# Residual block: dilated attention, spatial gating, memory attention, and final normalization

A Trainium2 kernel in Tile, and a series of changes to it. Each change is traced through the code, then its result is given.

Passes a, b, c and g project the input with hi/lo float32r splits and leave queries, keys, values, gates and branch outputs in DRAM. The attention part walks 16 units (8 heads by 2 halves) of 12 groups each: slot n loads values for group n+3, scores group n+2, exponentiates n+1, transposes n and runs `pv` for n-1. PE, ACT and DVE keep the written order there (`ORDERED`), while `nc.sync` DMAs and GpSimd work are placed by their dependences and by free slots. `Output.beside(n)` prepares the output phase next to the last slots, with n counted back from the end of the groups. `run` then multiplies the three branches by `w_out` in 16 rounds of 256 rows, adds the residual and normalizes.

## The inputs

The reference program's inputs, by name, type and shape:

~~~text
x: float32 [1, 4096, 1024]
mem: float32 [1, 256, 1024]
norm_g: float32 [1, 1024]
mem_norm_g: float32 [1, 1024]
w_in: float32 [1, 1024, 4608]
sg_ln_g: float32 [1, 512]
sg_ln_b: float32 [1, 512]
sg_w: float32 [1, 8, 128, 128]
sg_b: float32 [1, 8, 128]
w_mem_kv: float32 [1, 1024, 1024]
w_out: float32 [1, 1536, 1024]
rel_bias: float32 [32, 8]
final_norm_g: float32 [1024]
~~~

## The kernel

This version passes the check below. Parts that the changes do not touch are left out, as marked.

~~~python
import math
from contextlib import ExitStack
import numpy as np
import concourse.bass as bass
import concourse.tile as tile
from concourse import mybir
from concourse.masks import make_identity
F32 = mybir.dt.float32
F32R = mybir.dt.float32r
AF = mybir.ActivationFunctionType
ALU = mybir.AluOpType
AX = mybir.AxisListType
PSUM = bass.MemoryType.PSUM
DRAM = bass.MemoryType.DRAM
S = 4096
D = 1024
KT = 8
P = 128
TT = 512
NT = S // TT
NR = 16
NI = 256
HI = 128
NH = 8
HD = 64
CFG = (1, 4, 16)
EPS = 1e-6
NEG = -1e30
RL = 384
def f(ap):
    return ap.bitcast(F32)
def cls4(t):
    return t.rearrange("p (u a s) -> p a u s", a=4, s=16)
def cls16(t):
    return t.rearrange("p (u a s) -> p a u s", a=16, s=4)
ORDERED = {mybir.EngineType.PE, mybir.EngineType.Activation, mybir.EngineType.DVE}
class Builder:
    def __init__(self, ctx, tc, a):
        self.ctx, self.tc, self.nc, self.a = ctx, tc, tc.nc, a
        nc = self.nc
        self.const = ctx.enter_context(tc.tile_pool(name="const", bufs=1))
        self.dram = ctx.enter_context(tc.tile_pool(name="dram", bufs=1, space=DRAM))
        c = self.const
        self.ident = c.tile([P, P], F32, name="ident")
        make_identity(nc, self.ident)
        self.mhalf = c.tile([P, 8], F32, name="mhalf")
        nc.gpsimd.memset(self.mhalf, -1.0)
        nc.scalar.activation(self.mhalf, self.mhalf, AF.Copy, scale=0.5)
        self.g_in = c.tile([P, KT], F32, name="g_in")
        nc.sync.dma_start(self.g_in, a["norm_gT"])
        self.g_q = c.tile([P, KT], F32, name="g_q")
        nc.vector.tensor_scalar_mul(self.g_q, self.g_in, HD ** -0.5)
        self.g_mem = c.tile([P, KT], F32, name="g_mem")
        nc.sync.dma_start(self.g_mem, a["mem_norm_gT"])
        self.rs_x = c.tile([P, S // P], F32, name="rs_x")
        self.rs_m = c.tile([P, 2], F32, name="rs_m")
        def dt(name, shape):
            t = self.dram.tile(shape, F32, name=name)
            setattr(self, name, t)
# ... lines 60 to 69 left out
        dt("ymT", [512, S])
        dt("GT", [512, S])
        dt("oD", [3 * 512, S])
        dt("mD", [3, NH, S])
# ... lines 74 to 77 left out
    def after(self, inst, prev):
        if prev is not None:
            self.tc.add_manual_dep(inst.ins, prev.ins.name, mybir.DependencyInfo(mybir.DependencyClass.NoSync, mybir.DependencyReason.DATA),
                                   reason="order")
    def rsqrt(self, out, ss, n, pool):
        nc = self.nc
        w = ss.shape[1]
        t = pool.tile([P, 8], F32, name="rsq_t", tag="rsq_t", bufs=2)
        nc.vector.tensor_scalar(t[:, :w], ss, 1.0 / n, EPS, ALU.mult, ALU.add)
        nc.gpsimd.tensor_tensor(out, t[:, :w], self.mhalf[:, :w], ALU.pow)
    def bias_tables(self, p, pp):
        nc, a = self.nc, self.a
        rb = p.tile([33, NH], F32, name="rb", bufs=1)
        nc.sync.dma_start(rb[:32], a["rel_bias"])
        nc.gpsimd.memset(rb[32:33], NEG)
        for c in range(3):
            oh = p.tile([33, RL], F32, name="oh", bufs=2)
            nc.sync.dma_start(oh, a["onehot"][:, c, :])
            yield
            ps = pp.tile([P, 512], F32, name="btps", tag="misc", bufs=1)
            nc.tensor.matmul(ps[:NH, :RL], rb, oh, start=True, stop=True)
            rows = p.tile([NH, RL], F32, name="rows", bufs=2)
# ... lines 100 to 102 left out
        for i in range(3 * NH + 2):
            yield
            if i < 3 * NH:
                c, h = divmod(i, NH)
                raws[i] = p.tile([P, 256], F32, name="btraw", bufs=3)
# ... lines 108 to 113 left out
                elif c == 1:
                    for u in range(8):
                        nc.sync.dma_start(raws[i][16 * u:16 * u + 16],
                                          bass.AP(src.tensor, src.offset + 16 * u, [[1, 4], [4, 4], [1, 256]]))
                else:
                    nc.sync.dma_start(raws[i], bass.AP(src.tensor, src.offset, [[1, P], [1, 256]]))
            if i >= 2:
                c, h = divmod(i - 2, NH)
                nr = NR // CFG[c]
                tab = p.tile([P, 256], F32, name="bttab", bufs=2)
                rev = raws.pop(i - 2)[:, ::-1]
                ni = 4 if nr > 1 else P
                if c == 0:
                    for u in range(4):
                        nc.vector.tensor_copy(
                            tab[:, u * 64:(u + 1) * 64].rearrange("p (a b i) -> p a b i", a=4, b=4),
                            rev[:, u * 64:(u + 1) * 64].rearrange("p (i b a) -> p a b i", a=4, b=4))
                else:
                    nc.vector.tensor_copy(tab.rearrange("p (u r i) -> p u r i", r=nr, i=ni),
                                          rev.rearrange("p (u i r) -> p u r i", r=nr, i=ni))
                nc.sync.dma_start(self.tabD[h, :, c * 256:(c + 1) * 256], tab)
    def load_w_kt(self, i, src, g, kt):
        nc = self.nc
        pool = self.px if i == 0 else self.pw
        raw = self.px.tile([P, 512], F32, name="raw", tag="raw", bufs=5)
        nc.sync.dma_start(raw, src[kt * P:(kt + 1) * P, :])
        h = pool.tile([P, 512], F32R, name="wh", tag="wh%d" % i, bufs=8)
        lo = pool.tile([P, 512], F32R, name="wl", tag="wl%d" % i, bufs=8)
        nc.scalar.activation(h, raw, AF.Copy, scale=g[:, kt:kt + 1])
        nc.vector.scalar_tensor_tensor(lo, raw, g[:, kt:kt + 1], f(h), ALU.mult, ALU.subtract)
        return h, lo
    def load_w(self, i, src, g):
        hl = [self.load_w_kt(i, src, g, kt) for kt in range(KT)]
        return [x[0] for x in hl], [x[1] for x in hl]
    def w_in(self, c):
        return self.a["w_in"][:, c:c + 512]
    def load_x_kt(self, src, kt, n=TT):
        nc = self.nc
        raw = self.px.tile([P, 512], F32, name="raw", tag="raw", bufs=5)
        nc.sync.dma_start(raw[:, :n], src[kt * P:(kt + 1) * P, :])
        h = self.px.tile([P, TT], F32R, name="xh", tag="xh", bufs=10)
        lo = self.px.tile([P, TT], F32R, name="xl", tag="xl", bufs=10)
        nc.scalar.copy(h[:, :n], raw[:, :n])
        nc.vector.tensor_sub(lo[:, :n], raw[:, :n], f(h[:, :n]))
        return h, lo
    def load_x(self, src, n=TT):
        hl = [self.load_x_kt(src, kt, n) for kt in range(KT)]
        return [x[0] for x in hl], [x[1] for x in hl]
    def mm3(self, out, pairs):
        nc = self.nc
        n = len(pairs)
        for i, ((lh, ll), (rh, rl)) in enumerate(pairs):
            nc.tensor.matmul(out, lh, rh, start=i == 0, stop=False)
            nc.tensor.matmul(out, lh, rl, start=False, stop=False)
            nc.tensor.matmul(out, ll, rh, start=False, stop=i == n - 1)
    def proj_T(self, ps, W, X, cb, n=TT):
        c = slice(cb * P, (cb + 1) * P)
        self.mm3(ps[:, :n], [((W[0][k][:, c], W[1][k][:, c]), (X[0][k][:, :n], X[1][k][:, :n])) for k in range(KT)])
    def proj_N(self, ps, W, X, st):
        c = slice(st * P, (st + 1) * P)
        self.mm3(ps, [((X[0][k][:, c], X[1][k][:, c]), (W[0][k], W[1][k])) for k in range(KT)])
    def split(self, pool, src, shape, tag, bufs, scale=None):
        nc = self.nc
        h = pool.tile(shape, F32R, name=tag + "h", tag=tag + "h", bufs=bufs)
        lo = pool.tile(shape, F32R, name=tag + "l", tag=tag + "l", bufs=bufs)
        nc.scalar.copy(h, src)
        nc.vector.tensor_sub(lo, src, f(h))
        return h, lo
    def proj_T_outer(self, pss, W, X, cbs, mid=None):
        for k in range(KT):
            for ps, cb in zip(pss, cbs):
                c = slice(cb * P, (cb + 1) * P)
                for i, (l, r) in enumerate(((W[0][k][:, c], X[0][k]), (W[0][k][:, c], X[1][k]), (W[1][k][:, c], X[0][k]))):
                    self.nc.tensor.matmul(ps, l, r, start=k == 0 and i == 0, stop=k == KT - 1 and i == 2,
                                          skip_group_check=True)
    def load_mem(self, i):
        nc = self.nc
        raw = self.px.tile([P, 2, 256], F32, name="raw", tag="raw", bufs=5)
        nc.sync.dma_start(raw, self.a["memT"][2 * i * P:(2 * i + 2) * P, :].rearrange("(e p) t -> p e t", p=P))
        h = self.px.tile([P, 2, 256], F32R, name="xh", tag="xh", bufs=10)
        lo = self.px.tile([P, 2, 256], F32R, name="xl", tag="xl", bufs=10)
        nc.scalar.copy(h, raw)
        nc.vector.tensor_sub(lo, raw, f(h))
        return [(h[:, e], lo[:, e]) for e in range(2)]
    def pass_a(self):
        nc, tc, a = self.nc, self.tc, self.a
        with tc.tile_pool(name="pa", bufs=2, reuse_waits="tile") as p, \
                tc.tile_pool(name="ppa", bufs=2, space=PSUM, reuse_waits="tile") as pp:
            def acc():
                return pp.tile([P, 512], F32, name="acc", tag="acc", bufs=7)
            def values(T, X, rs):
                for j in range(4):
                    ps = acc()
                    self.proj_N(ps, self.Wv, X, j)
                    t = p.tile([P, TT], F32, name="t")
                    nc.vector.tensor_scalar_mul(t, ps, rs[:, j:j + 1])
                    nc.sync.dma_start(self.v1[T * TT + j * P:T * TT + (j + 1) * P, :], t)
                    for v, n in ((self.v4, 4), (self.v16, 16)):
                        for k in range(2):
                            U = 8 * T + 2 * j + k
                            nc.gpsimd.dma_start(bass.AP(v.tensor, v.offset + U * 64 // n * 512, [[S // n * 512, n], [512, 64 // n], [1, 512]]),
                                                t[k * HD:(k + 1) * HD])
            def mem_rstd():
                ss = p.tile([P, 4], F32, name="ss")
                for j in range(2):
                    self.sumsq(p, ss, j, a["mem"][j * P:(j + 1) * P, :])
                self.rsqrt(self.rs_m, ss[:, :2], D, p)
            bt = self.bias_tables(p, pp)
            for T in range(NT):
# ... lines 223 to 227 left out
                else:
                    X = self.load_x(xs)
                ss = p.tile([P, 4], F32, name="ss")
# ... lines 231 to 239 left out
                rsb = self.bcast(p, pp.tile([P, 512], F32, name="pr", tag="misc", bufs=1), rs, 4)
# ... lines 241 to 248 left out
                for W, done, dh, dl in ((Wq, pq, self.qH, self.qL), (Wk, pk, self.kH, self.kL)):
                    for cb in range(4):
                        if done and cb < len(done):
                            ps = done[cb]
                        else:
                            ps = acc()
                            self.proj_T(ps, W, X, cb)
                        t = p.tile([P, TT], F32, name="t")
                        nc.vector.tensor_mul(t, ps, rsb)
                        rows = slice(cb * P, (cb + 1) * P)
                        h, lo = self.split(p, t, [P, TT], "qk", 2)
                        nc.sync.dma_start(dh[rows, ts_], f(h))
                        nc.sync.dma_start(dl[rows, ts_], f(lo))
# ... lines 262 to 267 left out
    def sumsq(self, p, ss, j, src):
        xn = p.tile([P, D], F32, name="xn")
        self.nc.sync.dma_start(xn, src)
        self.nc.scalar.activation(xn, xn, AF.Square, accum_out=ss[:, j:j + 1])
    def bcast(self, p, pr, rs, n):
        for j in range(n):
            self.nc.tensor.matmul(pr[:, j * P:(j + 1) * P], rs[:, j:j + 1].broadcast_to([P, P]), self.ident,
                                  start=True, stop=True)
        rsb = p.tile([P, TT], F32, name="rsb", bufs=2)
        self.nc.scalar.copy(rsb[:, :n * P], pr[:, :n * P])
        return rsb
    def pass_b(self):
        nc, tc, a = self.nc, self.tc, self.a
        w_in = a["w_in"]
        with tc.tile_pool(name="pb", bufs=1, reuse_waits="tile") as p, tc.tile_pool(name="ppb", bufs=2, space=PSUM, reuse_waits="tile") as pp:
            rsn = self.rs_x
            raw = p.tile([P, 8, P], F32, name="sgraw", tag="u")
            nc.sync.dma_start(raw, a["sg_wT"])
            sw = self.split(p, raw, [P, 8, P], "sgw", 1)
            sgb = p.tile([P, 8], F32, name="sgb")
            nc.sync.dma_start(sgb, a["sg_bT"])
            lng = p.tile([P, 512], F32, name="lng")
            nc.sync.dma_start(lng, a["sg_ln_g"].broadcast_to([P, 512]))
            lnb = p.tile([P, 512], F32, name="lnb")
            nc.sync.dma_start(lnb, a["sg_ln_b"].broadcast_to([P, 512]))
            W = {0: self.Wvv}
            for T in range(NT):
                if T == NT - 1:
                    self.order.enter_context(tc.manual_schedule(engines=ORDERED))
                X = self.load_x(a["xT_s"][:, T * TT:(T + 1) * TT])
                vvh = p.tile([P, 4, 512], F32R, name="vvh")
                vvl = p.tile([P, 4, 512], F32R, name="vvl")
                u = p.tile([P, 4, 512], F32, name="u", tag="u")
                for j in range(4):
                    rs = rsn[:, 4 * T + j:4 * T + j + 1]
                    ps = pp.tile([P, 512], F32, name="acc", tag="acc", bufs=4)
                    self.proj_N(ps, W[0], X, j)
                    t = p.tile([P, 512], F32, name="t", tag="t1", bufs=3)
                    nc.scalar.activation(t, ps, AF.Gelu_apprx_tanh, scale=rs)
                    st = p.tile([P, 6], F32, name="st", bufs=2)
                    nc.vector.bn_stats(st, t)
                    mv = p.tile([P, 2], F32, name="mv", bufs=2)
                    nc.vector.bn_aggr(mv, st)
                    rv = p.tile([P, 1], F32, name="rv", bufs=2)
# ... lines 312 to 322 left out
                for j in range(4):
                    rs = rsn[:, 4 * T + j:4 * T + j + 1]
                    ps = pp.tile([P, 512], F32, name="acc", tag="acc", bufs=4)
# ... lines 326 to 329 left out
                for j in range(4):
                    rs = rsn[:, 4 * T + j:4 * T + j + 1]
                    ps = pp.tile([P, 512], F32, name="acc", tag="acc", bufs=4)
                    self.proj_N(ps, W[2], X, j)
                    t = p.tile([P, 512], F32, name="t", tag="t1", bufs=3)
# ... lines 335 to 338 left out
                for g2 in range(4):
                    pm = pp.tile([P, 2, 256], F32, name="pm", bufs=4)
# ... lines 341 to 348 left out
    def pass_c(self, env):
        nc, tc, a = self.nc, self.tc, self.a
        sc = 128 ** -0.5
        with tc.tile_pool(name="pc", bufs=1, reuse_waits="tile") as p, \
                tc.tile_pool(name="ppc", bufs=2, space=PSUM, reuse_waits="tile") as pp:
            kmh = p.tile([P, 4, 256], F32R, name="kmh")
            kml = p.tile([P, 4, 256], F32R, name="kml")
            vmh = p.tile([P, 2, 512], F32R, name="vmh")
            vml = p.tile([P, 2, 512], F32R, name="vml")
            def block(W, X, cb, rsb):
                ps = pp.tile([P, 512], F32, name="acc", tag="acc", bufs=3)
                self.proj_T(ps, W, X, cb)
                t = p.tile([P, TT], F32, name="t", bufs=2)
                nc.vector.tensor_mul(t, ps, rsb)
                return t
            def scores(m, q):
                prs = []
                for s2 in range(2):
                    ps = pp.tile([P, 2, 256], F32, name="s", tag="s", bufs=2)
# ... lines 368 to 370 left out
                    mx = p.tile([P, 2], F32, name="mx", bufs=2)
                    nc.vector.tensor_reduce(mx, ps, AX.X, ALU.max)
                    nc.vector.tensor_scalar_mul(mx, mx, -sc)
                    pr = p.tile([P, 2, 256], F32, name="pr", bufs=3)
                    l = p.tile([P, 2], F32, name="l", bufs=2)
# ... lines 376 to 383 left out
            def transposes(prs):
                pts = []
                for mt in range(2):
                    pt = pp.tile([P, 512], F32, name="pt", tag="pt", bufs=2)
                    for s in range(4):
                        nc.tensor.transpose(pt[:, s * P:(s + 1) * P], prs[s // 2][:, s % 2, mt * P:(mt + 1) * P], self.ident)
                    pts.append(self.split(p, pt, [P, 512], "pt", 2))
                return pts
            def values(m, pts, sil, ts_):
                rows = slice(m * P, (m + 1) * P)
                om = pp.tile([P, 512], F32, name="om", bufs=1)
                self.mm3(om, [((vmh[:, mt, rows], vml[:, mt, rows]), pts[mt]) for mt in range(2)])
                y = p.tile([P, TT], F32, name="y", bufs=2)
                nc.vector.tensor_mul(y, om, sil)
                nc.sync.dma_start(self.ymT[rows, ts_], y)
            def acc(m=0):
                return pp.tile([P, 512], F32, name="acc", tag="acc", bufs=3)
            X = self.mem
# ... lines 402 to 411 left out
            for j in range(2):
                t = p.tile([P, TT], F32, name="t", bufs=2)
# ... lines 414 to 425 left out
            for m in range(4):
                t = p.tile([P, TT], F32, name="t", bufs=2)
# ... lines 428 to 432 left out
            for T in range(NT):
                ts_ = slice(T * TT, (T + 1) * TT)
                X = self.load_x(a["xT_s"][:, ts_])
                rsb = p.tile([P, TT], F32, name="rsb", bufs=2)
                nc.sync.dma_start(rsb, self.rD[:, ts_].broadcast_to([P, TT]))
                for m in range(4):
                    q = self.split(p, block(self.Wqm, X, m, rsb), [P, TT], "qm", 2)
                    if step[0]:
                        m_, prs, sil, w = step[0]
                        step[1] = m_, transposes(prs), sil, w
                    t = block(Wgm, X, m, rsb)
                    sil = p.tile([P, TT], F32, name="sil", bufs=3)
# ... lines 445 to 456 left out
    def pass_g(self, env):
        nc, a = self.nc, self.a
        X = self.load_x(a["xT_s"][:, :TT])
        for T in range(NT):
            ts_ = slice(T * TT, (T + 1) * TT)
            p, hl = None, []
            for m in range(4):
                if p is not env["p"]:
                    p = env["p"]
                    rsb = p.tile([P, TT], F32, name="rsb", bufs=2)
                    nc.sync.dma_start(rsb, self.rD[:, ts_].broadcast_to([P, TT]))
                if T < NT - 1:
                    ps = env["acc"](m)
                    self.proj_T(ps, self.Wga, X, m)
                else:
                    if m == 0:
                        pss = [env["acc"](i) for i in range(4)]
# ... lines 474 to 487 left out
                t = p.tile([P, TT], F32, name="t", bufs=env["t"])
                nc.vector.tensor_mul(t, ps, rsb)
                nc.scalar.activation(t, t, AF.Silu)
                (nc.scalar if T == NT - 1 else nc.sync).dma_start(self.GT[m * P:(m + 1) * P, ts_], t)
                yield
            X = [x[0] for x in hl], [x[1] for x in hl]
    def attention(self, gates, env, right):
        nc, tc, a = self.nc, self.tc, self.a
        LEAD = 2
        units = [(h, half) for h in range(NH) for half in range(2)]
        with tc.tile_pool(name="te", bufs=1, reuse_waits="tile") as te, \
                tc.tile_pool(name="td", bufs=1, reuse_waits="tile") as td, \
                tc.tile_pool(name="atp", bufs=2, space=PSUM, reuse_waits="tile") as pp, ExitStack() as late, ExitStack() as mid:
# ... lines 501 to 503 left out
            def groups(half):
                out = []
                for c, d in enumerate(CFG):
                    w = P * d // NR
                    for g in range(4):
                        blks = []
                        for jj in range(4):
                            if c == 0:
                                cls, J = 0, 16 * half + 4 * g + jj
                            elif c == 1:
                                cls, J = g, 4 * half + jj
                            else:
                                cls, J = 4 * g + jj, half
                            nu = 2 * NI // w
# ... lines 518 to 522 left out
            def alloc_unit(u):
                h, half = units[u]
                e = {}
                if half == 0:
                    p = (te, tl)[h % 2]
                    for t in ("khh", "kll"):
                        e[t] = p.tile([P, S], F32R, name=t)
                    e["tab"] = p.tile([P, 3, 256], F32, name="tab")
                else:
                    for t in ("khh", "kll", "tab"):
                        e[t] = st[u - 1][t]
                e["q", 0] = (te, tl)[u % 2].tile([P, S // 2], F32R, name="qs0")
                e["mcol"] = te.tile([P, P], F32, name="mcol", bufs=2)
# ... lines 536 to 539 left out
            def load_unit(u):
# ... lines 541 to 544 left out
                L = [(e["q", 0][:HD], self.qH[hs, qs]), (e["q", 0][HD:], self.qL[hs, qs])]
                if half == 0:
# ... lines 547 to 550 left out
                    L.insert(6, (e["tab"], self.tabD[h].rearrange("p (c k) -> p c k", c=3)))
                return [lambda o=o, i=i: nc.sync.dma_start(f(o) if o.dtype == F32R else o, i) for o, i in L]
            def by_class(u, c):
                e = st[u]
                e["q", c] = (te, tl)[c - 1].tile([P, S // 2], F32R, name="qs%d" % c)
                cls = (cls4, cls16)[c - 1]
                for i in range(4):
                    w = (1, 4)[c - 1]
                    nc.gpsimd.tensor_copy(e["q", c][:, 512 * i:512 * (i + 1)].rearrange("p (a u s) -> p a u s", a=w, s=16 // w),
                                          f(cls(e["q", 0])[:, w * i:w * (i + 1)]))
            def stage1(u, gi, b2):
                e = st[u]
                half = units[u][1]
                G = e["groups"][gi]
                c, d, g = G["c"], G["d"], G["g"]
                if b2 == 0:
                    e["ring"][gi] = te.tile([P, 4, 256], F32, name="ring", bufs=3)
# ... lines 568 to 570 left out
                ps = pp.tile([P, 2, 256], F32, name="s", tag="s", bufs=3)
                for b1 in range(2):
                    bi = 2 * b2 + b1
                    B = G["blks"][bi]
                    q = e["q", c][:, P * (4 * g + bi):P * (4 * g + bi + 1)]
                    for i, k in enumerate((e["khh"], e["kll"])):
                        if c == 0:
                            kv = k[:, B["u0"] * 64:B["u1"] * 64]
                        elif c == 1:
                            kv = cls4(k)[:, B["cls"], 4 * B["u0"]:4 * B["u1"], :]
                        else:
                            kv = cls16(k)[:, B["cls"], 16 * B["u0"]:16 * B["u1"], :]
                        nc.tensor.matmul(ps[:, b1, :B["n"]], q, kv, start=i == 0, stop=i == 1)
                for b1 in range(2):
                    bi = 2 * b2 + b1
                    B = G["blks"][bi]
# ... lines 587 to 591 left out
            def maxima(u):
                e = st[u]
                h, half = units[u]
                ps = pp.tile([P, 512], F32, name="x", tag="s", bufs=3)
                nc.tensor.transpose(ps[:, :P], e["mcol"], self.ident)
                rows = te.tile([48, P], F32, name="mrows", bufs=2)
                nc.vector.tensor_copy(rows, ps[:48, :P])
                def dst(c, o, *dims):
                    return bass.AP(self.mD.tensor, self.mD.offset + (c * NH + h) * S + half * 2048 + o, list(map(list, dims)))
# ... lines 601 to 605 left out
            def load_v(u, gi):
                e = st[u]
                h, half = units[u]
                G = e["groups"][gi]
                c, g, blks = G["c"], G["g"], G["blks"]
                v = (self.v1, self.v4, self.v16)[c]
                def src(row, *dims):
                    return bass.AP(v.tensor, v.offset + h * HD + row * 512, [[512 * a, n] for a, n in dims] + [[1, HD]])
                if c < 2:
                    vt = te.tile([P, 5, HD + 1], F32, name="vt", bufs=4)
                    nc.gpsimd.memset(vt[:, :, HD:], 1.0)
                    t0 = 1 if blks[0]["nA"] < P else 0
                    t1 = 4 if blks[3]["nB"] < P else 5
                    U0 = 2 * blks[0]["J"] - 1
                    def ld(part, n, U, t, cnt):
                        nc.sync.dma_start(vt[part:part + n, t:t + cnt, :HD], src(1024 * c * g + 64 * U, (1, n), (P, cnt)))
                    ld(0, P, U0 + 2 * t0, t0, t1 - t0)
                    if t0 == 1:
                        ld(0, 64, 0, 0, 1)
                        nc.gpsimd.memset(vt[64:, 0, :], 0.0)
                    if t1 == 4:
                        ld(64, 64, U0 + 8, 4, 1)
                        nc.gpsimd.memset(vt[:64, 4, :], 0.0)
                    e["v", gi] = vt
                else:
                    vz, hz = self.vz[h % 2], self.hz[self.nz]
                    self.nz = (self.nz + 1) % len(self.hz)
# ... lines 633 to 639 left out
            def place(bi, half):
                return 384 * (bi // 2) + 192 * (bi % 2 ^ half)
            def exps(u, gi, b2):
                e = st[u]
                G = e["groups"][gi]
                ring = e["ring"][gi]
                col = G["col"]
                if b2 == 0:
                    e["negm"] = te.tile([P, 4], F32, name="negm", bufs=3)
                    nc.vector.tensor_scalar_mul(e["negm"], e["mcol"][:, col:col + 4], -1.0)
                    e["p", gi] = tm.tile([P, 4, 256], F32, name="p", bufs=2)
                else:
                    e["ring"].pop(gi)
                for bi in (2 * b2, 2 * b2 + 1):
# ... lines 654 to 661 left out
            def transposes(u, gi, b2):
                e = st[u]
                half = units[u][1]
                G = e["groups"][gi]
                c, blks = G["c"], G["blks"]
                pt_ = e["p", gi]
                def part(bi, which):
                    n = blks[bi]["n"]
                    return pt_[:, bi, :P] if which == 0 else pt_[:, bi, n - P:n]
                flat = pt_.rearrange("p a k -> p (a k)")
                pt = pp.tile([P, 4, P], F32, name="pt", bufs=3)
                if c < 2:
                    if b2 == 0:
                        e["pt", gi] = tm.tile([P, 4, 2, P], F32, name="ph", bufs=2)
# ... lines 676 to 679 left out
                elif b2 == 0:
                    pf = tm.tile([P, 4, P], F32, name="pf", bufs=2)
# ... lines 682 to 686 left out
                else:
                    pq = tm.tile([P, 2, P], F32, name="pq", bufs=2)
# ... lines 689 to 694 left out
            def pv(u, gi):
                e = st[u]
                h, half = units[u]
                G = e["groups"][gi]
                c, blks, g = G["c"], G["blks"], G["g"]
                if g == 0:
                    e["oacc"] = tl.tile([P, S // 2], F32, name="oacc", bufs=3)[:HD + 1]
                oacc = e["oacc"]
                o = pp.tile([P, 512], F32, name="o", bufs=2)[:HD + 1]
                if c < 2:
                    vt = e.pop(("v", gi))
                    pT = e.pop(("pt", gi)).rearrange("p a b q -> p (a b q)")
                    for t in range(5):
                        c0, c1 = max(0, t * 256 - 128), min(1024, t * 256 + 128)
                        o0, o1 = max(0, (t - 1) * P), min(512, (t + 1) * P)
                        nc.tensor.matmul(o[:, o0:o1], vt[:, t, :], pT[:, c0:c1], start=t == 0, stop=t == 4, skip_group_check=True)
                    if c == 0:
                        dst = oacc[:, 512 * g:512 * (g + 1)]
                    else:
                        dst, o = cls4(oacc)[:, g], o.rearrange("p (u s) -> p u s", s=16)
                else:
                    vz, hz = e.pop(("v", gi))
                    pf, pq = e.pop(("pt", gi))
# ... lines 718 to 725 left out
                if g == 3:
                    XQ = nc.gpsimd if 12 * u + gi < n1 - 8 else nc.sync
# ... lines 728 to 734 left out
            def next_unit(u):
                alloc_unit(u)
                pend.extend(load_unit(u))
            def step1(a1, b2):
                u, gi = divmod(a1, 12)
                if gi == 4 and b2 == 0 and 0 < u < len(units) - 1:
                    next_unit(u + 1)
                if pend:
                    pend.pop(0)()
                stage1(u, gi, b2)
                if gi == 11 and b2 == 1:
                    maxima(u)
            def slot(n):
                if 0 <= n + 3 < n1:
                    load_v(*divmod(n + 3, 12))
                for b2 in range(2):
                    if 0 <= n < n1:
                        transposes(*divmod(n, 12), b2)
                    if 0 <= n + LEAD < n1:
                        step1(n + LEAD, b2)
                    if 0 <= n + 1 < n1:
                        exps(*divmod(n + 1, 12), b2)
                if 0 <= n - 1 < n1:
                    pv(*divmod(n - 1, 12))
            with tc.manual_schedule(engines=ORDERED):
                with tc.tile_pool(name="pg", bufs=2, reuse_waits="tile") as pg:
                    env["p"], env["t"] = pg, 4
                    env["acc"] = lambda m: pp.tile([P, 512], F32, name="acc", tag="pt", bufs=3) if m < 3 else \
                        pp.tile([P, 512], F32, name="acc", tag="o", bufs=2)
                    for i, _ in enumerate(gates):
# ... lines 765 to 771 left out
                        if i == 26:
                            right.close()
                            tl = late.enter_context(tc.tile_pool(name="tl", bufs=1, side="right", reuse_waits="tile"))
# ... lines 775 to 780 left out
            with tc.manual_schedule(engines=ORDERED):
                tm = mid.enter_context(tc.tile_pool(name="tm", bufs=1, side="right", reuse_waits="tile"))
                self.nz = 0
                self.vz = [tm.tile([P, 16, HD + 1], F32, name="vz%d" % i) for i in range(2)]
                self.hz = [tm.tile([P, 4, HD + 1], F32, name="hz%d" % i) for i in range(5)]
# ... lines 786 to 792 left out
                load_v(0, 2)
                out = Output(self, te, tl, td, tm, pp, late, mid)
                exps(0, 0, 0)
                exps(0, 0, 1)
# ... lines 797 to 800 left out
class Output:
    def __init__(self, b, te, tl, td, tm, pp, late, mid):
        self.b, self.nc, self.a = b, b.nc, b.a
        self.te, self.tl, self.td, self.tm, self.pp, self.late, self.mid = te, tl, td, tm, pp, late, mid
        self.W = [([None] * 12, [None] * 12) for _ in range(2)]
        self.Y = [[None] * 2 for _ in range(3)]
        self.todo = [(kt, cg) for rg in (1, 2, 0) for cg in range(2) for kt in range(4 * rg, 4 * rg + 4)]
        self.loaded = self.split = 0
    def raw(self, i):
        return self.raws[i if i < 8 else i % 4]
    def weights(self):
        i = self.loaded
        if i < 24 and i < self.split + (8 if i < 12 else 4):
            kt, cg = self.todo[i]
            self.nc.sync.dma_start(self.raw(i), self.a["w_out"][kt * P:(kt + 1) * P, cg * 512:(cg + 1) * 512])
            self.loaded += 1
    def split_w(self, how):
        nc = self.nc
        i = self.split
        kt, cg = self.todo[i]
        h, lo = self.W[cg][0][kt], self.W[cg][1][kt] = next(self.place)
        raw = self.raw(i)
        if how == "pool":
            nc.gpsimd.tensor_copy(h, raw)
            nc.gpsimd.tensor_sub(lo, raw, f(h))
        else:
            if how == "dve":
                nc.vector.tensor_copy(h, raw)
            else:
                nc.scalar.copy(h, raw)
            nc.vector.tensor_sub(lo, raw, f(h))
        self.split += 1
    def places(self):
        yield self.w3k[:, 6], self.w3k[:, 7]
        for tag, n in (("qs0", 2), ("qs2", 2), ("khh", 4), ("kll", 4)):
            t = self.tl.tile([P, 2 * n, 512], F32R, name="w" + tag, tag=tag)
            for i in range(n):
                yield t[:, 2 * i], t[:, 2 * i + 1]
        for _ in range(3):
            t = self.te.tile([P, 2, 512], F32R, name="wring", tag="ring", bufs=3)
            yield t[:, 0], t[:, 1]
        for i in range(8):
            t = self.p.tile([P, 2, 512], F32R, name="w%d" % i)
            yield t[:, 0], t[:, 1]
    def beside(self, n):
        te, td = self.te, self.td
        if n == -18:
            self.place = self.places()
            raw = te.tile([P, 4, 512], F32, name="raw", tag="qs0")
            rawx = self.tm.tile([P, 4, 512], F32, name="rawx")
            self.raws = [r[:, i] for r in (raw, rawx) for i in range(4)]
            og = te.tile([P, 16, NI], F32, name="og", tag="khh")
            self.w3k = te.tile([P, 8, 512], F32R, name="w3k", tag="kll")
            self.at = og[:, :12], f(self.w3k).rearrange("p a b -> p (a b)")[:, :12 * NI].rearrange("p (n t) -> p n t", t=NI), og[:, 12:]
        if -18 <= n < -9:
            self.weights()
            if n == -15:
                self.split_w("pool")
        if n in (-8, -7):
            self.split_w("pool")
            self.weights()
        if n == -10:
            self.load_og(0)
        if n == -8:
            self.load_l(0)
        if n == -6:
            self.join_l(0)
            self.load_w3(0)
        if n == -5:
            t = te.tile([P, 4, 512], F32, name="io", tag="qs1")
            self.sgn = [t[:, 0], t[:, 1]]
            self.ym = [t[:, 2 + i].rearrange("p (b t) -> p b t", t=NI) for i in range(2)]
            self.sg = [td.tile([P, 4, 512], F32R, name="sgA")]
            self.mm = [td.tile([P, 4, 512], F32R, name="mmA")]
            self.load_sg(0)
            self.load_mm(0)
        if n == -3:
            self.prep_sg(0)
        if n == -2:
            self.join_att()
            self.split_w("dve")
            self.weights()
        if n == -1:
            self.prep_mm(0)
            self.split_w("dve")
            self.weights()
        if n >= 0:
            for _ in range(2):
                self.split_w("act")
                self.weights()
    def load_l(self, half):
        t = [self.te.tile([P, 3, P], F32, name=n, tag="vt", bufs=4) for n in ("m3", "l3")]
        for c in range(3):
            for x, src in zip(t, (self.b.mD, self.b.lD)):
                self.nc.sync.dma_start(x[:, c], self.half_l(src, half, c))
        self.ml = t
    def join_l(self, half):
        nc = self.nc
        m3, l3 = self.ml
        m = self.te.tile([P, P], F32, name="m", tag="vt", bufs=4)
        nc.vector.tensor_max(m, m3[:, 0], m3[:, 1])
        nc.vector.tensor_max(m, m, m3[:, 2])
        for c in range(3):
            nc.vector.tensor_sub(m3[:, c], m3[:, c], m)
        nc.scalar.activation(m3, m3, AF.Exp)
        nc.vector.tensor_mul(l3, l3, m3)
        nc.vector.tensor_add(m, l3[:, 0], l3[:, 1])
        nc.vector.tensor_add(m, m, l3[:, 2])
        nc.vector.reciprocal(m, m)
        for c in range(3):
            nc.vector.tensor_mul(m3[:, c], m3[:, c], m)
            nc.sync.dma_start(self.half_l(self.b.wD, half, c), m3[:, c])
    def half_l(self, t, half, c):
        return t[c].rearrange("h (a t) -> h a t", t=P)[:, 16 * half:16 * half + 16, :]
    def load_sg(self, r):
        ysr = self.b.ysg.rearrange("(r i) d -> r i d", r=NR)
        for hf in range(2):
            self.nc.sync.dma_start(self.sgn[hf], ysr[r, hf * P:(hf + 1) * P, :])
    def prep_sg(self, r):
        nc = self.nc
        t = self.sg[r % 2].rearrange("p (s a) (b t) -> p s (a b) t", s=2, t=NI)
        for c2 in range(2):
            ps = self.pp.tile([P, 2, NI], F32, name="tp", tag="pt", bufs=3)
# ... lines 924 to 930 left out
        self.Y[1][r % 2] = t[:, 0], t[:, 1]
    def load_mm(self, r):
        for i in range(2):
            self.nc.sync.dma_start(self.ym[i], self.cols(self.b.ymT, r)[:, 2 * i:2 * i + 2])
    def cols(self, t, r):
        return t[:, r * NI:(r + 1) * NI].rearrange("(b p) t -> p b t", p=P)
    def prep_mm(self, r):
        t = self.mm[r % 2].rearrange("p (s a) (b t) -> p s (a b) t", s=2, t=NI)
        for i in range(2):
            h, lo = t[:, 0, 2 * i:2 * i + 2], t[:, 1, 2 * i:2 * i + 2]
            self.nc.scalar.copy(h, self.ym[i])
            self.nc.vector.tensor_sub(lo, self.ym[i], f(h))
        self.Y[2][r % 2] = t[:, 0], t[:, 1]
    def load_att(self, r):
        self.load_og(r)
        self.load_w3(r)
    def load_og(self, r):
        nc, b = self.nc, self.b
        o3, w3, gt = self.at
        nc.sync.dma_start(o3, b.oD[:, r * NI:(r + 1) * NI].rearrange("(n p) t -> p n t", p=P))
        nc.sync.dma_start(gt, self.cols(b.GT, r))
    def load_w3(self, r):
        nc, b = self.nc, self.b
        for e in range(2):
            src = bass.AP(b.wD.tensor, b.wD.offset + e * S + r * NI, [[0, HD], [2 * S, 12], [1, NI]])
            nc.sync.dma_start(self.at[1][e * HD:(e + 1) * HD], src)
    def join_att(self):
        nc = self.nc
        o3, w3, gt = self.at
        nc.vector.tensor_mul(o3, o3, w3)
        o = o3[:, :4]
        nc.gpsimd.tensor_add(o, o, o3[:, 4:8])
        nc.gpsimd.tensor_add(o, o, o3[:, 8:])
    def prep_att(self, r):
        nc = self.nc
        o3, w3, gt = self.at
        o = o3[:, :4]
        nc.vector.tensor_mul(o, o, gt)
        t = self.aa[r % 2].rearrange("p (s a) (b t) -> p s (a b) t", s=2, t=NI)
        nc.scalar.copy(t[:, 0], o)
        nc.vector.tensor_sub(t[:, 1], o, f(t[:, 0]))
        self.Y[0][r % 2] = t[:, 0], t[:, 1]
    def mms(self, ps, r, hf, cg, rgs):
        nc = self.nc
        ts_ = slice(hf * P, (hf + 1) * P)
        wh, wl = self.W[cg]
        for rg in rgs:
            yh, yl = self.Y[rg][r % 2]
            for k in range(4):
                kt = 4 * rg + k
                for i, (l, w) in enumerate(((yh, wh), (yh, wl), (yl, wh))):
                    yield lambda l=l[:, k, ts_], w=w[kt], a=rg == 1 and k + i == 0, o=rg == 0 and k == 3 and i == 2: \
                        nc.tensor.matmul(ps, l, w, start=a, stop=o, skip_group_check=True)
    def load_xt(self, r, hf):
        self.xt[hf] = self.p.tile([P, D], F32, name="xt", bufs=2)
        self.nc.sync.dma_start(self.xt[hf], self.a["x_s"].rearrange("(r i) d -> r i d", r=NR)[r, hf * P:(hf + 1) * P, :])
    def resid(self, ps, hf, cg):
        x = self.xt[hf][:, cg * 512:(cg + 1) * 512]
        self.nc.vector.tensor_add(x, ps, x)
        if cg == 0:
            self.ss[hf] = self.p.tile([P, 2], F32, name="ss", bufs=2)
        junk = self.pp.tile([P, 512], F32, name="junk", tag="o", bufs=2)
        self.nc.scalar.activation(junk, x, AF.Square, accum_out=self.ss[hf][:, cg:cg + 1])
    def norm(self, out, r, hf):
        nc, p, xt = self.nc, self.p, self.xt[hf]
        ss = p.tile([P, 1], F32, name="st", bufs=2)
        nc.vector.tensor_add(ss, self.ss[hf][:, 0:1], self.ss[hf][:, 1:2])
        rs = p.tile([P, 1], F32, name="rs", bufs=2)
        self.b.rsqrt(rs, ss, D, p)
        nc.vector.scalar_tensor_tensor(xt, xt, rs, self.fg, ALU.mult, ALU.mult)
        nc.sync.dma_start(out.rearrange("(r i) d -> r i d", r=NR)[r, hf * P:(hf + 1) * P, :], xt)
        if r < NR - 1:
            self.load_xt(r + 1, hf)
    def run(self, out):
        nc, te, tl = self.nc, self.te, self.tl
        while self.split < 8:
            self.split_w("act")
            self.weights()
        self.mid.close()
        self.p = self.late.enter_context(self.b.tc.tile_pool(name="p3", bufs=1, side="right", reuse_waits="tile"))
        self.xt, self.ss = [None, None], [None, None]
        while self.split < 14:
            self.split_w("act")
            self.weights()
        self.aa = [tl.tile([P, 4, 512], F32R, name="aa", tag="oacc", bufs=3)]
        self.prep_att(0)
        self.load_att(1)
        for t in (self.sg, self.mm):
            t.append(tl.tile([P, 4, 512], F32R, name="ys", tag="oacc", bufs=3))
        self.load_sg(1)
        self.load_mm(1)
        while self.split < 24:
            self.split_w("act")
            self.weights()
        self.fg = self.p.tile([P, D], F32, name="fg")
        nc.sync.dma_start(self.fg, self.a["final_g"].broadcast_to([P, D]))
        for hf in range(2):
            self.load_xt(0, hf)
        self.aa.append(te.tile([P, 4, 512], F32R, name="aa", tag="qs0"))
        accs = [self.pp.tile([P, 512], F32, name="acc", tag="s", bufs=3) for _ in range(3)] + \
            [self.pp.tile([P, 512], F32, name="acc", tag="pt", bufs=3)]
        for rg in (1, 2):
            parts = [list(self.mms(accs[i], 0, i // 2, i % 2, (rg,))) for i in range(4)]
            for cg in range(2):
                for k in range(4):
# ... lines 1036 to 1038 left out
        for r in range(NR):
            for i in range(4):
# ... lines 1041 to 1043 left out
                else:
                    ps, rgs = self.pp.tile([P, 512], F32, name="acc", tag="s", bufs=3), (1, 2, 0)
# ... lines 1046 to 1048 left out
                if i == 0 and r < NR - 1:
                    self.prep_sg(r + 1)
                    self.prep_mm(r + 1)
                    if r < NR - 2:
                        self.load_sg(r + 2)
                        self.load_mm(r + 2)
                    if r == 2:
                        self.load_l(1)
                    if r == 3:
                        self.join_l(1)
                if i == 1:
                    self.norm(out, r, 0)
                    if r < NR - 1:
                        self.join_att()
                        self.prep_att(r + 1)
                        if r < NR - 2:
                            self.load_att(r + 2)
            self.norm(out, r, 1)
def build(tc, a, phases="ABCT3", dump=None):
    with ExitStack() as ctx:
        b = Builder(ctx, tc, a)
        with ExitStack() as right:
            b.px = right.enter_context(tc.tile_pool(name="px", bufs=2, side="right", reuse_waits="tile"))
            env = {}
            with tc.tile_pool(name="pw", bufs=2, reuse_waits="tile") as b.pw:
# ... lines 1074 to 1083 left out
def t5_bucket(rel):
    half = 16
    max_exact = half // 2
    ret = (rel > 0).astype(np.int32) * half
    n = np.abs(rel)
    large = max_exact + (np.log(np.maximum(n, 1).astype(np.float32) / max_exact)
                         / math.log(1024 / max_exact) * (half - max_exact)).astype(np.int32)
    large = np.minimum(large, half - 1)
    return (ret + np.where(n < max_exact, n, large)).astype(np.int32)
def onehot():
    o = np.zeros((33, 3, RL), np.float32)
    for c, d in enumerate(CFG):
        rel = 191 - np.arange(RL)
        ok = np.abs(rel) <= 64
        bk = np.where(ok, t5_bucket(rel * d), 32)
        o[bk, c, np.arange(RL)] = 1.0
    return o
# ... lines 1101 to 1123 left out
_OUT_SHAPE = (S, D)
def kernel(**inputs):
# ... lines 1126 to 1130 left out
    for name, arr in arrs.items():
        arrays[f"in_{name}"] = arr
        a[name] = nc.dram_tensor(f"in_{name}", arr.shape, mybir.dt.from_np(arr.dtype), kind="ExternalInput").ap()
    a["out"] = nc.dram_tensor("out_y", _OUT_SHAPE, F32, kind="ExternalOutput").ap()
# ... lines 1135 to 1140 left out
~~~

## The check

Each version is built for the chip and then run in the instruction-level simulator with its race detector on. The run must end, and the outputs must be finite and agree with the reference within bounds. A version can fail by a data race (a PSUM bank conflict among them), a semaphore race, a deadlock, NaN or inf, wrong values, a read of memory that it has not written, or a refusal by the build. The simulator fills memory that was never written with NaN and refuses most reads of bytes that still belong to an earlier tile. Tile gives a tile its slot at its first write; tiles of one tag take their slots in the order in which the code first writes them, while other ready work may be reordered; a deadlock over slots is found when the kernel is built.

## Change 1, to the kernel above

~~~diff
--- before.py
+++ after.py
@@ -861,11 +861,13 @@
             self.weights()
         if n == -10:
             self.load_og(0)
+        if n == -9:
+            self.load_l(0)
         if n == -8:
-            self.load_l(0)
-        if n == -6:
             self.join_l(0)
+        if n == -7:
             self.load_w3(0)
+            self.load_gt(0)
         if n == -5:
             t = te.tile([P, 4, 512], F32, name="io", tag="qs1")
             self.sgn = [t[:, 0], t[:, 1]]
@@ -889,7 +891,13 @@
                 self.split_w("act")
                 self.weights()
     def load_l(self, half):
-        t = [self.te.tile([P, 3, P], F32, name=n, tag="vt", bufs=4) for n in ("m3", "l3")]
+        if half == 0:
+            room = self.at[2].rearrange("p a b -> p (a b)")
+            t = [room[:, 3 * P * i:3 * P * (i + 1)].rearrange("p (c t) -> p c t", c=3) for i in range(2)]
+            self.m = room[:, 6 * P:7 * P]
+        else:
+            t = [self.te.tile([P, 3, P], F32, name=n, tag="vt", bufs=4) for n in ("m3", "l3")]
+            self.m = self.te.tile([P, P], F32, name="m", tag="vt", bufs=4)
         for c in range(3):
             for x, src in zip(t, (self.b.mD, self.b.lD)):
                 self.nc.sync.dma_start(x[:, c], self.half_l(src, half, c))
@@ -897,7 +905,7 @@
     def join_l(self, half):
         nc = self.nc
         m3, l3 = self.ml
-        m = self.te.tile([P, P], F32, name="m", tag="vt", bufs=4)
+        m = self.m
         nc.vector.tensor_max(m, m3[:, 0], m3[:, 1])
         nc.vector.tensor_max(m, m, m3[:, 2])
         for c in range(3):
@@ -944,11 +952,13 @@
     def load_att(self, r):
         self.load_og(r)
         self.load_w3(r)
+        self.load_gt(r)
     def load_og(self, r):
         nc, b = self.nc, self.b
         o3, w3, gt = self.at
         nc.sync.dma_start(o3, b.oD[:, r * NI:(r + 1) * NI].rearrange("(n p) t -> p n t", p=P))
-        nc.sync.dma_start(gt, self.cols(b.GT, r))
+    def load_gt(self, r):
+        self.nc.sync.dma_start(self.at[2], self.cols(self.b.GT, r))
     def load_w3(self, r):
         nc, b = self.nc, self.b
         for e in range(2):
@@ -1014,14 +1024,15 @@
             self.weights()
         self.aa = [tl.tile([P, 4, 512], F32R, name="aa", tag="oacc", bufs=3)]
         self.prep_att(0)
-        self.load_att(1)
         for t in (self.sg, self.mm):
             t.append(tl.tile([P, 4, 512], F32R, name="ys", tag="oacc", bufs=3))
-        self.load_sg(1)
-        self.load_mm(1)
         while self.split < 24:
             self.split_w("act")
             self.weights()
+            if self.split == 20:
+                self.load_sg(1)
+                self.load_mm(1)
+        self.load_att(1)
         self.fg = self.p.tile([P, D], F32, name="fg")
         nc.sync.dma_start(self.fg, self.a["final_g"].broadcast_to([P, D]))
         for hf in range(2):
~~~

The change places half 0's m3, l3 and m inside self.at[2], moves the GT load into load_gt, and reorders the loads in beside and run. Two things are to be checked: whether join_l(0) has finished with its views of self.at[2] before load_gt(0) writes there, and whether load_sg(1), load_mm(1) and load_att(1) are each issued once, ahead of the code that reads their data.

`room` is `self.at[2]` flattened, 4 x 256 = 1024 floats per partition: m3 takes 0-383, l3 384-767, `self.m` 768-895. `load_l(0)` at -9 comes after `pv(14, 11)` in slot -12, half 0's last. `join_l(0)` at -8 computes in these views and sends m3 to `wD`. `load_gt(0)` is traced at -7 into the same tile `og`, so its DMA waits for every access of `join_l(0)`, the DMA reads of m3 included. `load_og(0)` touches only `og[:, :12]`. `prep_att(0)` in `run` therefore reads round 0's GT.

The last weight loop raises `self.split` by one per trip from 14 to 24, so `self.split == 20` is true once, and `load_att(1)`, now with `load_gt`, stands once after the loop. Their buffers were last read by `prep_sg(0)` at -3, `join_att()` at -2, `prep_mm(0)` at -1 and `prep_att(0)` before the loop. Their readers, `prep_sg(1)`, `prep_mm(1)`, `join_att()` and `prep_att(1)`, stand in round r = 0, and that round's own loads start at r + 2. Half 1 takes three `vt` tiles from four slots.

Verdict: it passes the check.

Result: the version passed the check.

## Change 2, to the kernel above

~~~diff
--- before.py
+++ after.py
@@ -889,7 +889,13 @@
                 self.split_w("act")
                 self.weights()
     def load_l(self, half):
-        t = [self.te.tile([P, 3, P], F32, name=n, tag="vt", bufs=4) for n in ("m3", "l3")]
+        if half == 0:
+            room = self.at[2].rearrange("p a b -> p (a b)")
+            t = [room[:, 3 * P * i:3 * P * (i + 1)].rearrange("p (c t) -> p c t", c=3) for i in range(2)]
+            self.m = room[:, 6 * P:7 * P]
+        else:
+            t = [self.te.tile([P, 3, P], F32, name=n, tag="vt", bufs=4) for n in ("m3", "l3")]
+            self.m = self.te.tile([P, P], F32, name="m", tag="vt", bufs=4)
         for c in range(3):
             for x, src in zip(t, (self.b.mD, self.b.lD)):
                 self.nc.sync.dma_start(x[:, c], self.half_l(src, half, c))
~~~

The change makes load_l(0) use views of self.at[2] for m3, l3 and self.m, while load_l(1) takes all three from tag vt. Two things are to be checked: whether self.at[2] holds round 0's columns of GT when prep_att(0) reads gt, and whether the four vt slots can serve m3, l3, self.m and join_l's own m in half 1.

`load_og(0)` at -10 brings round 0's GT into `gt`, which is `self.at[2]`, 1024 floats per partition in four blocks of 256. `room` is the same 1024 floats. `load_l(0)` at -8 sends mD into floats 0-383 and lD into 384-767. Both go to the tile `og` after the GT DMA in the code, so the write-after-write order puts GT first and these on top.

`join_l(0)` at -6 then turns m3 into weights and l3 into products in place. The next DMA into `gt` is in `load_att(1)`, which `run` calls after `self.prep_att(0)`. So `nc.vector.tensor_mul(o, o, gt)` for round 0 finds softmax data in blocks 0, 1 and 2; only block 3 is still GT.

In half 1, m3 and l3 are written by DMA and `join_l` writes its own `m`. The `self.m` tile is never written and takes no slot, so three of four `vt` slots are used and this place holds. The attention branch of output rows 0-255 is gated by wrong numbers.

Verdict: it gives wrong values.

Result: the version gave wrong values.

~~~text
output 0 (1, 4096, 1024): relative error 2.596e-02 (under 2e-2 is asked for); farthest at (0, 211, 466): -0.9758228659629822 for -3.010852336883545
~~~

## Change 3, on top of change 1

~~~diff
--- before.py
+++ after.py
@@ -905,7 +905,7 @@
     def join_l(self, half):
         nc = self.nc
         m3, l3 = self.ml
-        m = self.m
+        m = self.te.tile([P, P], F32, name="m", tag="vt", bufs=4)
         nc.vector.tensor_max(m, m3[:, 0], m3[:, 1])
         nc.vector.tensor_max(m, m, m3[:, 2])
         for c in range(3):
~~~

The change makes join_l take m as a new tile of tag vt in both halves, instead of using the self.m that load_l sets. Two things are to be checked: whether the four vt slots can serve m3, l3, self.m and m in half 1, and whether m's slot in join_l(0) is released by work that does not wait behind join_l(0) in engine order.

In half 1, `load_l(1)` calls for m3, l3 and `self.m`, and `join_l(1)` for `m`. A tile takes its slot at its first write. m3 and l3 are written by DMAs and `m` by `tensor_max`, while `self.m` is now never written. Three of the four `vt` slots serve them. The value tiles of unit 15 were all read by `pv(15, 7)` in slot -4 or earlier, long before `run` reaches r == 2, so the first place holds.

In half 0, m3 and l3 lie in `self.at[2]`, so `m` is the only new `vt` tile. Let s be the last slot before `join_l(0)`. The four slots then hold the values of groups s to s+3, and `m` takes group s's, freed by `pv` in slot s+1. That `pv` needs `transposes` of group s, traced in slot s, ahead of `join_l(0)`. The PE work before it in slot s+1 uses exponentials from slot s, and of tags `pt` and `s` (`bufs=3`, two tiles a slot) only buffers emptied by slot s; the `o` tile of that `pv` (`bufs=2`, one a slot) takes the buffer used in slot s-1. None of it waits on `join_l(0)`, so `m` gets its slot and DVE goes on.

Verdict: it passes the check.

Result: the version passed the check.
